# A change to a kernel

A Trainium2 kernel in raw Bass. Each change is traced through the code before it is run; then its result is given, and at the end why.

## The inputs

From the reference program:

~~~python
D_MODEL = 2048
BATCH = 1
SEQ = 256
DEPTH = 1
MLA_HEADS = 8
QK_NOPE = 128
QK_ROPE = 64
V_HEAD = 128
Q_LORA = 512
KV_LORA = 512
ROPE_THETA = 10000.0
SWA_Q_HEADS = 16
SWA_KV_HEADS = 2
SWA_GROUP = SWA_Q_HEADS // SWA_KV_HEADS
SWA_HEAD_DIM = 64
WINDOW = 128
BLOCK = 128
REL_BUCKETS = 32
REL_MAX_DIST = 128
MLP_HIDDEN = 4 * D_MODEL
EPS = 1e-6
MLA_WIDTH = MLA_HEADS * V_HEAD
SWA_WIDTH = SWA_Q_HEADS * SWA_HEAD_DIM
MIX_WIDTH = MLA_WIDTH + SWA_WIDTH
SWA_KV_WIDTH = SWA_KV_HEADS * SWA_HEAD_DIM
IN_WIDTH = Q_LORA + KV_LORA + QK_ROPE + SWA_WIDTH + 2 * SWA_KV_WIDTH
IN_SPLIT_POINTS = (
    Q_LORA,
    Q_LORA + KV_LORA,
    Q_LORA + KV_LORA + QK_ROPE,
    Q_LORA + KV_LORA + QK_ROPE + SWA_WIDTH,
    Q_LORA + KV_LORA + QK_ROPE + SWA_WIDTH + SWA_KV_WIDTH,
)
N_MEM = 256
D_MIX = D_MODEL
D_DELTA = D_MIX // 2
D_CONV = D_MIX - D_DELTA
DN_HEADS = 8
DN_HEAD_DIM = D_DELTA // DN_HEADS
DN_CONV_W = 4
DN_CHUNK = 64
CF_CONV_W = 31
XA_HEADS = 4
def setup_inputs(seed=0):
    out = dict(first_inputs(seed))
    for name, value in second_inputs(seed + 1).items():
        if name != "x":
            out[name + "_2"] = value
    return out
def setup_inputs(seed=0):
    import zlib
    import numpy as np
    out = dict(_drawn_inputs(seed))
    spreads = {}
    factors = {'q_a_norm': 6.762,
     'kv_a_norm': 4.733,
     'sinks': 5.742,
     'norm_mix_g_2': 3.559,
     'dn_norm_g_2': 8.0,
     'cf_dw_b_2': 3.141,
     'cf_ln_g_2': 19.651,
     'cf_ln_b_2': 19.602,
     'norm_xa_g_2': 8.0,
     'norm_mem_g_2': 8.0,
     'norm_mlp_g_2': 12.626,
     'norm_final_g_2': 8.004}
    for name, (base, spread) in spreads.items():
        noise = np.random.default_rng([zlib.crc32(name.encode()), seed]).standard_normal(out[name].shape)
        drawn = base * np.exp(spread * noise) if base else spread * noise
        out[name] = __import__('jax').numpy.asarray(drawn.astype(out[name].dtype))
    for name, factor in factors.items():
        out[name] = (out[name] * factor).astype(out[name].dtype)
    return out
~~~

## The kernel

This version passes the check below. Parts that the changes do not touch are left out, as marked.

~~~python
from contextlib import ExitStack
import numpy as np
import concourse.bass as bass
from concourse import mybir
P = 128
F32 = mybir.dt.float32
F32R = mybir.dt.float32r
BF16 = mybir.dt.bfloat16
I32 = mybir.dt.int32
ALU = mybir.AluOpType
ACT = mybir.ActivationFunctionType
AX = mybir.AxisListType.X
ADD, SUB, MUL, MAX, MIN = ALU.add, ALU.subtract, ALU.mult, ALU.max, ALU.min
NEG = -1.0e30
EPS = 1e-6
LOW = -87.0
D = 2048
KT = D // P
TWO_PI = 2.0 * np.pi
C1 = 6.28125
C2 = float(np.float32(np.round((TWO_PI - C1) * 2.0**22) / 2.0**22))
C3 = float(TWO_PI - C1 - C2)
MAGIC = 1.5 * 2.0**23
NW = 3
NR = 4
LEVELS = (1, 2, 4, 8, 16, 32, 64)
CONST_COLS = {}
# ... lines 28 to 48 left out
    at, cols = 0, []
# ... lines 50 to 55 left out
    def __init__(self, prog, name):
        self.prog, self.name, self.ops, self.seen = prog, name, [], {}
# ... lines 58 to 70 left out
def flat(ws):
    if ws is None:
        return
    if isinstance(ws, tuple) and len(ws) == 2 and isinstance(ws[0], str):
        yield ws
        return
    for w in ws:
        yield from flat(w)
class Prog:
    def __init__(self, nc):
        self.nc, self.count, self.owner = nc, {}, {}
        self.sync, self.pool, self.act, self.dve, self.pe = (
            Queue(self, n) for n in ("sync", "gpsimd", "scalar", "vector", "tensor"))
    def run(self, ctx):
        nc = self.nc
        sems = {n: ctx.enter_context(nc.semaphore(n)) for n in self.count}
        block = ctx.enter_context(nc.Block())
        def body(q):
            def emit(eng):
                for fn, sig, val in q.ops:
                    if fn is None:
                        eng.wait_ge(sems[sig], val)
                    elif sig is None:
                        fn(eng)
                    else:
                        fn(eng).then_inc(sems[sig], val)
            return emit
# ... lines 98 to 102 left out
class Stage:
    def __init__(self, p, name):
        self.p, self.name = p, name
    def act(self, out, in_, func, *w, **kw):
        return self.p.act.do(lambda e: e.activation(out, in_, func, **kw), w, self.name + "_a")
    def tt(self, out, a, b, op, *w):
        return self.p.dve.do(lambda e: e.tensor_tensor(out, a, b, op), w, self.name + "_v")
    def ptt(self, out, a, b, op, *w):
        return self.p.pool.do(lambda e: e.tensor_tensor(out, a, b, op), w, self.name + "_g")
    def ts(self, out, a, s1, op0, *w, s2=None, op1=None):
        if op1 is None:
            return self.p.dve.do(lambda e: e.tensor_scalar(out, a, s1, None, op0), w, self.name + "_v")
        return self.p.dve.do(lambda e: e.tensor_scalar(out, a, s1, s2, op0, op1), w, self.name + "_v")
    def stt(self, out, a, s, b, op0, op1, *w, accum_out=None):
        return self.p.dve.do(lambda e: e.scalar_tensor_tensor(out, a, s, b, op0, op1, accum_out=accum_out),
                             w, self.name + "_v")
    def red(self, out, a, op, *w):
        return self.p.dve.do(lambda e: e.tensor_reduce(out, a, AX, op), w, self.name + "_v")
    def copy(self, out, a, *w):
        return self.p.dve.do(lambda e: e.tensor_copy(out, a), w, self.name + "_v")
    def pred(self, out, mask, data, *w):
        return self.p.dve.do(lambda e: e.copy_predicated(out, mask, data), w, self.name + "_v")
    def recip(self, out, a, *w):
        return self.p.dve.do(lambda e: e.reciprocal(out, a), w, self.name + "_v")
    def vset(self, out, c, *w):
        return self.p.dve.do(lambda e: e.memset(out, c), w, self.name + "_v")
    def mm(self, out, l, r, *w, start=True, stop=True, sig=True):
        return self.p.pe.do(lambda e: e.matmul(out, l, r, start=start, stop=stop), w,
                            self.name + "_t" if sig else None)
    def tr(self, out, a, ident, *w, sig=True):
        return self.p.pe.do(lambda e: e.transpose(out, a, ident), w, self.name + "_t" if sig else None)
class Banks:
    def __init__(self, aps):
        self.aps, self.ready = aps, [(i, []) for i in range(len(aps))]
    def get(self):
        i, toks = self.ready.pop(0)
        return i, self.aps[i], toks
    def free(self, i, *toks):
        self.ready.append((i, list(toks)))
def rr(*gens):
    gens = list(gens)
    while gens:
        for g in list(gens):
            if next(g, "end") == "end":
                gens.remove(g)
        yield
def chain(*gens):
    for g in gens:
        yield from g
def one_step():
    yield
def build(nc, A, out):
    p = Prog(nc)
    base = -(-nc.sbuf_base // 64) * 64
    at = [base]
    def place(name, shape, dt, offset=None):
        n = int(np.prod(shape[1:])) * (2 if dt == BF16 else 4)
        if offset is None:
            offset = at[0]
            at[0] += -(-n // 64) * 64
        assert offset + n <= nc.sbuf_usable_end, (name, offset + n, nc.sbuf_usable_end)
        return nc.alloc_sbuf_tensor_at(name, shape, dt, offset=offset), offset
    Wt, _ = place("Wt", [P, NW, 2048], F32)
    WH, _ = place("WH", [P, NR, 1024], F32R)
    WL, _ = place("WL", [P, NR, 1024], F32R)
# ... lines 168 to 171 left out
    CST, _ = place("CST", [P, ncc], F32)
    COL1, _ = place("COL1", [P, 128], F32)
    COL2, _ = place("COL2", [P, 3], F32)
    DNW, _ = place("DNW", [P, 96], F32)
    CFW, _ = place("CFW", [P, 248], F32)
    IDB, _ = place("IDB", [P, P], BF16)
    RBB, _ = place("RBB", [P, 3, 64], BF16)
    SINK, _ = place("SINK", [P, 16], F32)
    ALOG, _ = place("ALOG", [P, 16], F32)
    CS, _ = place("CS", [P, 2, 2, 32], F32)
    SM, _ = place("SM", [P, 576], F32)
    JK, _ = place("JK", [P, 512], F32)
    ar0 = at[0]
    sm_at = [0]
    def small(n):
        a = SM[:, sm_at[0]:sm_at[0] + n]
        sm_at[0] += n
        assert sm_at[0] <= 576
        return a
    def arena(name, shape, off, dt=F32):
        return place(name, shape, dt, ar0 + off)[0]
    def inht(name, shape, off, dt=F32):
        return place(name, shape, dt, ht0 + off)[0]
    def inh(name, shape, off, dt=F32):
        return place(name, shape, dt, h0 + off)[0]
    def inxt(name, shape, off, dt=F32):
        return place(name, shape, dt, xt0 + off)[0]
    def cst(name):
        a, b = CONST_COLS[name]
        return CST[:, a:b]
    ps = [nc.alloc_psum_tensor(f"ps{i}", [P, 512], F32) for i in range(8)]
    G = [[ps[0], ps[1]], [ps[2], ps[3]]]
    banks = Banks([t[:, :] for t in ps[4:]])
    def dma(q, o, i, *w, sig):
        return q.do(lambda e: e.dma_start(o, i), w, sig, 16)
    plan, order = [], []
    def add_gemm(key, W, kts, chunks, segs=None):
        nk = kts[1] - kts[0]
        if segs is None:
            segs = [(ci, 0, nk) for ci in range(len(chunks))]
        seen, full = {}, []
        for ci, ka, kb in segs:
            first = ci not in seen
            seen[ci] = seen.get(ci, 0) + kb - ka
            full.append((ci, ka, kb, first, seen[ci] == nk))
            c0, w = chunks[ci]
            for k0 in range(kts[0] + ka, kts[0] + kb, 4):
                plan.append((W, k0, c0, w))
        order.append((key, chunks, full))
# ... lines 221 to 225 left out
    def pump():
        for g in list(bg):
            if next(g, "end") == "end":
                bg.remove(g)
    def finish_bg():
        while bg:
            pump()
# ... lines 233 to 235 left out
        W, k0, c0, w = plan[i]
# ... lines 237 to 258 left out
    st_g = Stage(p, "gemm")
    def gemm(key, X, xtok, evac):
        k, chunks, segs = order[state["gemm"]]
        assert k == key, (k, key)
        state["gemm"] += 1
        gset = {}
        for ci, ka, kb, first, last_seg in segs:
            c0, w = chunks[ci]
            if first:
                gset[ci] = state["gset"]
                state["gset"] ^= 1
            gs = gset[ci]
            tok = None
            for k2 in range(ka, kb, 2):
                i = state["half"]
                split_to(i + NR - 1)
                state["half"] += 1
                for kt in (k2, k2 + 1):
                    while xtok[kt] is None:
                        assert bg
                        pump()
                for kk in range(2):
                    kt = k2 + kk
                    wh, wl = (t[:, i % NR, kk * w:(kk + 1) * w] for t in (WH, WL))
                    start, stop = first and kt == ka, last_seg and kt == kb - 1
                    for tb in range(2):
                        o = G[gs][tb][:, 0:w]
                        xh, xl = X(0, kt)[:, tb * P:(tb + 1) * P], X(1, kt)[:, tb * P:(tb + 1) * P]
                        ready = (split_tok[i], xtok[kt], gfree[gs][tb] if start else None)
                        last = kk == 1 and tb == 1
                        st_g.mm(o, xh, wh, ready, start=start, stop=False, sig=False)
                        st_g.mm(o, xh, wl, start=False, stop=False, sig=False)
                        tok = st_g.mm(o, xl, wh, start=False, stop=stop, sig=last)
                pe_free[i] = tok
                pump()
            if last_seg:
                gfree[gs] = evac(ci, c0, w, [G[gs][tb][:, 0:w] for tb in range(2)], tok)
        return tok
    def cols(a, b):
        return [(c, min(512, b - c)) for c in range(a, b, 512)]
    up_chunks = [[(e * 1024, 512), (e * 1024 + 512, 512)] for e in range(8)]
    add_gemm("w_in", A["w_in"], (0, KT), [(1024, 512), (1536, 512), (2048, 320), (0, 512), (512, 512)])
    QKV = ["q0", "q1", "kv0", "kv1", "q2", "kv2", "kv3"]
    for key in QKV:
        c = 512 * int(key[-1])
        add_gemm(key, A["w_q_b" if key[0] == "q" else "w_kv_b"], (0, 4), [(c, 512)])
    add_gemm("w_out", A["w_out"], (0, KT), cols(0, D),
             [(0, 8, 16), (1, 8, 16), (0, 0, 8), (1, 0, 8), (2, 0, 16), (3, 0, 16)])
    def plan_mlp(tag, up, down):
        add_gemm(tag + "u0", up, (0, KT), up_chunks[0])
        for e in range(8):
            if e < 7:
                add_gemm(f"{tag}u{e + 1}", up, (0, KT), up_chunks[e + 1])
            add_gemm(f"{tag}d{e}", down, (8 * e, 8 * e + 8), cols(0, D))
    plan_mlp("m1", A["w_up"], A["w_down"])
# ... lines 314 to 318 left out
             [(0, 8, 16), (1, 8, 16), (0, 0, 8), (1, 0, 8), (2, 0, 16), (3, 0, 16)])
    add_gemm("xq", A["xa_wq_2"], (0, KT), cols(0, D))
    add_gemm("xo", A["xa_wo_2"], (0, KT), cols(0, D),
             [(0, 0, 12), (1, 0, 12), (0, 12, 16), (1, 12, 16), (2, 0, 16), (3, 0, 16)])
    plan_mlp("m2", A["mlp_w1_2"], A["mlp_w2_2"])
    c1 = CONST_COLS["le"][0]
    x_v = A["x"].rearrange("a (b p) n -> p (a b) n", p=P)
    q = p.sync
    GR = arena("GR", [112, P], 60416)
    GR2 = arena("GR2", [P, 3, P], 60928)
    PI = arena("PI", [P, 2 + 256], 62464, I32)
    RBF = arena("RBF", [P, 64], 63552)
    RB1 = arena("RB1", [P, 2, 64], 63808)
    PR = arena("PR", [2, P], 64320, I32)
    GR3 = arena("GR3", [3, P], 64832)
    GRA = arena("GRA", [16, P], 65344)
    PF = inht("PF", [P, 2 + 256], 29824)
    st0 = Stage(p, "prep")
    t_c = dma(q, CST[:, 0:c1], A["consts"][:, 0:c1], sig="ld_const")
    t_a = dma(q, GRA[:, :], A["attn_norm"].rearrange("(k p) -> k p", p=P), sig="ld_gain0")
    t_x = []
    def load_x(c):
        t_x.append(dma(q, H[:, :, c * 512:(c + 1) * 512], x_v[:, :, c * 512:(c + 1) * 512], sig=f"ld_x{c}"))
    load_x(0)
    load(0)
# ... lines 344 to 352 left out
    for name, n in rows:
        gcol[name] = 16 + r0
        r0 += n
    t_rows, t_misc, t_c2, t_late, t_rb = [], [], [], [], []
    t_z = st0.vset(RBF[:, :], 0.0)
    def gen_loads():
        dma(q, PR[0:2, :], A["positions"].rearrange("(b p) -> b p", p=P), sig="ld_misc")
# ... lines 360 to 377 left out
        yield
        dma(q, SINK[:, :], A["sinks"].partition_broadcast(P), sig="ld_late")
        dma(q, ALOG[:, 0:8], A["dn_a_log_2"].partition_broadcast(P), sig="ld_late")
        t_late.append(dma(q, ALOG[:, 8:16], A["dn_dt_bias_2"].partition_broadcast(P), sig="ld_late"))
        yield
        yield
    ident = cst("ident")
    def g1(name, kt):
        c = gcol[name] + kt
        return COL1[:, c:c + 1]
    bi, bk, bf = banks.get()
    t = st0.tr(bk[:, 0:16], GRA[:, :], ident[0:16, 0:16], bf, t_c, t_a)
    t_col0 = st0.copy(COL1[:, 0:16], bk[:, 0:16], t)
    banks.free(bi, t_col0)
    p.act.do(lambda e: e.preload_act_table_set("natural_log_exp_and_others"))
    t_cols, t_idb, t_rbb, t_pf = [], [], [], []
    def gen_prep():
        yield from gen_loads()
        bi, bk, bf = banks.get()
        st0.tr(bk[:, 0:112], GR[:, :], ident[0:112, 0:112], bf, t_rows, sig=False)
        st0.tr(bk[:, 112:208], GR2[0:96, 0, :], ident[0:96, 0:96], sig=False)
        st0.tr(bk[:, 208:332], GR2[0:124, 1, :], ident[0:124, 0:124], sig=False)
        t = st0.tr(bk[:, 332:456], GR2[0:124, 2, :], ident[0:124, 0:124])
        t_cols.extend([st0.copy(COL1[:, 16:128], bk[:, 0:112], t), st0.copy(DNW[:, :], bk[:, 112:208], t),
                       st0.copy(CFW[:, :], bk[:, 208:456], t)])
        banks.free(bi, t_cols)
        yield
        t_pr = st0.copy(GR3[0:2, :], PR[0:2, :], t_misc)
        t_pf.append(st0.copy(PF[:, 2:258], PI[:, 2:258], t_misc))
        t_idb.append(st0.copy(IDB[:, :], ident, t_c))
        a = st0.copy(RBB[:, 0, :], RBF[:, :], t_rb)
        b = st0.tt(RB1[:, 0, :], RBF[:, :], RBB[:, 0, :], SUB, a)
        yield
        bi, bk, bf = banks.get()
        t = st0.tr(bk[:, 0:3], GR3[0:3, :], ident[0:3, 0:3], t_pr, bf)
        a = st0.copy(RBB[:, 1, :], RB1[:, 0, :], b)
        b = st0.tt(RB1[:, 1, :], RB1[:, 0, :], RBB[:, 1, :], SUB, a)
        t_rbb.append(st0.copy(RBB[:, 2, :], RB1[:, 1, :], b))
        a = st0.copy(COL2[:, :], bk[:, 0:3], t)
        banks.free(bi, a)
        t_pf.append(st0.copy(PF[:, 0:2], COL2[:, 0:2], a))
        yield
    def gains(name):
        return t_col0 if name == "attn_norm" else t_cols
    def newton(st, r, x, t, scale, *w):
        a = st.ts(x, x, scale, MUL, w, s2=EPS, op1=ADD)
        b = st.stt(t, r, -0.5, r, MUL, MUL, w)
        b = st.tt(t, t, x, MUL, a, b)
        return st.stt(r, t, 1.5, r, ADD, MUL, b)
    jk = [None]
    def rsqrt_of(st, rs, ss, lv, scale, *w):
        a = st.act(lv, ss, ACT.Ln, w, t_c, scale=scale, bias=cst("eps"))
        a = st.act(rs, lv, ACT.Exp, a, scale=-0.5)
        return newton(st, rs, ss, lv, scale, a)
    def square_sum(st, src, dst, *w):
        jk[0] = st.act(JK[:, 0:src.shape[-1]], src, ACT.Square, w, jk[0], accum_out=dst)
        return jk[0]
    class Norm:
        def __init__(self, name, src, kts, gain, dst, done, row_gain=None, squared=False):
            self.st, self.src, self.kts, self.gain, self.dst, self.done = Stage(p, name), src, kts, gain, dst, done
            self.n, self.row_gain, self.squared = kts // 4, row_gain, squared
            self.sums = [small(2 * self.n).rearrange("p (b c) -> p b c", b=2) for _ in range(1 + (row_gain is not None))]
            self.ss, self.lv, self.rs, self.r1 = (small(2) for _ in range(4))
            self.sq, self.seen, self.tok = [], 0, None
        def chunk(self, c, toks, dfree=None):
# ... lines 443 to 476 left out
        def scale(self):
# ... lines 478 to 490 left out
            return a
        def ready(self):
            while self.tok is None:
                assert bg
                pump()
            return self.tok
    def h_chunk(tb, c):
        return H[:, tb, c * 512:(c + 1) * 512]
    def xt(part, kt):
        return XT[:, part, kt, :]
    def ht(part, kt):
        return HT[:, part, kt, :]
    def split2(st, hi, lo, src, *w):
        a = st.act(hi, src, ACT.Copy, *w)
        return st.tt(lo, src, hi.bitcast(F32), SUB, a, *w)
# ... lines 506 to 512 left out
    PC = arena("PC", [P, 2, 1024], 8192 - 8192)
    PS = arena("PS", [P, 2, 1344], 8192)
    BIAS = arena("BIAS", [P, 16, 2, P], 18944)
    CT = arena("CT", [P, 2, 8, 256], 35328, F32R)
    KD = arena("KD", [P, 2, 2, 2, 64], 51712)
    KRT = arena("KRT", [P, 256], 53760)
    RT = arena("RT", [P, 4, 256], 54784)
    TMP = arena("TMP", [P, 2, P], 58880)
    CC = inht("CC", [P, 64, 33], 16384, BF16)
    OH = inht("OH", [P, 64, 32], 20608, BF16)
    OHT = inht("OHT", [P, 2, 1024], 24704, BF16)
    ND = inht("ND", [P, 2, P], 28800)
    stb = Stage(p, "bias")
    t_bias = [None]
    def gen_angles():
        st = Stage(p, "rope0")
        ang, n, nh, nl, r, c = (RT[:, i // 2, (i % 2) * 128:(i % 2) * 128 + 64].rearrange("p (b k) -> p b k", b=2)
                                for i in range(6))
        for tb in range(2):
# ... lines 532 to 553 left out
    def gen_bias():
        st = stb
        a = st.ts(ND[:, 0, :], PF[:, 2:130], -1.0, MUL, t_pf, s2=PF[:, 0:1], op1=ADD)
        b = st.ts(ND[:, 1, :], PF[:, 2:130], -1.0, MUL, s2=PF[:, 1:2], op1=ADD)
        c = st.ts(TMP[:, 0, :], PF[:, 130:258], -1.0, MUL, s2=PF[:, 1:2], op1=ADD)
        b = st.pred(ND[:, 1, :], cst("ge").bitcast(I32), TMP[:, 0, :], b, c, t_c2)
        a = st.ts(ND[:, :, :], ND[:, :, :], 0.0, MAX, a, b)
        yield
        oht_free = None
        ends = [None, None]
        todo = [(blk, hf) for blk in range(2) for hf in range(2)]
        def above(k, *w):
            blk, hf = todo[k]
            nd = ND[:, blk, hf * 64:hf * 64 + 64].unsqueeze(2).to_broadcast([P, 64, 33])
            thr = cst("bounds").unsqueeze(1).to_broadcast([P, 64, 33])
            return st.tt(CC[:, :, :], nd, thr, ALU.is_ge, a, w)
        def onehot(c, free):
            return st.tt(OH[:, :, :], CC[:, :, 0:32], CC[:, :, 1:33], SUB, c, free)
        c = above(0)
        yield
        o = onehot(c, None)
        yield
        yield from gen_angles()
        for k, (blk, hf) in enumerate(todo):
            ev = []
            for g2 in range(2):
                bi, bk, bf = banks.get()
                bb = bk.bitcast(BF16)
                for g in range(8):
                    k0 = (g2 * 8 + g) * 4
                    t = st.tr(bb[:, g * P:(g + 1) * P], OH[:, k0:k0 + 4, :].rearrange("p k j -> p (k j)"),
                              IDB[:, :], o, bf, t_idb, sig=(g == 7))
                e = st.act(OHT[:, g2, :], bb, ACT.Copy, t, oht_free)
                ev.append(e)
                banks.free(bi, e)
            oh_free = t
            if k < 3:
                c = above(k + 1, o)
            yield
            for g2 in range(2):
                bi, bk, bf = banks.get()
                for g in range(8):
                    for part in range(3):
                        t = st.mm(bk[:, g * 64:(g + 1) * 64], OHT[:, g2, g * P:(g + 1) * P], RBB[:, part, :],
                                  ev[g2], bf, t_rbb, start=(part == 0), stop=(part == 2),
                                  sig=(g == 7 and part == 2))
                oht_free = t
                k0 = hf * 64 + g2 * 32
                dst = BIAS[:, :, blk, k0:k0 + 32].rearrange("p h k -> p k h")
                src = bk.rearrange("p (k h) -> p k h", h=16)
                if blk == 0:
                    e = st.tt(dst, src, cst("negq")[:, k0:k0 + 32].unsqueeze(2).to_broadcast([P, 32, 16]), ADD, t)
                else:
                    e = st.act(dst, src, ACT.Copy, t)
                banks.free(bi, e)
                ends[blk] = e
                if g2 == 0 and k < 3:
                    o = onehot(c, oh_free)
                yield
        t_bias[0] = ends
    tok_p = {}
    def ev_win(ci, c0, w, acc, tok):
        st = Stage(p, "evwin")
        res = []
        ci = (ci + 2) % 5
        for tb in range(2):
            dst = PC[:, tb, c0:c0 + w] if ci < 2 else PS[:, tb, c0 - 1024:c0 - 1024 + w]
            pre = n_in.ready()
            e = (st.act(dst, acc[tb], ACT.Copy, tok, pre, scale=n_in.rs[:, 0:1]) if tb == 0
                 else st.ts(dst, acc[tb], n_in.rs[:, 1:2], MUL, tok, pre))
# ... lines 624 to 628 left out
    tok_c = [[None] * 4, [None] * 4]
    n_c = [Norm(f"ln_c{ci}", lambda tb, c, o=512 * ci: PC[:, tb, o:o + 512], 4, nm,
                lambda part, kt, o=4 * ci: CT[:, part, o + kt, :], tok_c[ci])
           for ci, nm in enumerate(("q_a_norm", "kv_a_norm"))]
    Q = inht("Q", [P, 2, 1536], 0)
    KV = inht("KV", [P, 2, 2048], 12288)
    st2 = Stage(p, "rope")
    st3 = Stage(p, "swa")
    QST = inh("QST", [P, 8, 256], 0)
    KTD = inh("KTD", [P, 2, 256], 8192)
    PTS2 = [[inh(f"PTS0{i}", [P, 2, 3, P], 10240 + 3072 * i) for i in range(2)],
            [arena("PTS10", [P, 2, 3, P], 68096), inht("PTS11", [P, 2, 3, P], 28672)]]
    S = arena("S", [P, 2, 2, 4, P], 59904)
    t_win = [None]
    tok_q, tok_kv = {}, {}
    t_kr, t_swa = [None], [None]
    def rope(x1, x2, nh, *w):
        c, sn = (CS[:, i, :, :].unsqueeze(2).to_broadcast([P, 2, nh, 32]) for i in range(2))
        t = [RT[:, i, 0:64 * nh].rearrange("p (b h k) -> p b h k", b=2, h=nh) for i in range(4)]
        a = [st2.tt(t[0], x1, c, MUL, w, t_cs[0]), st2.tt(t[1], x2, sn, MUL),
             st2.tt(t[2], x2, c, MUL), st2.tt(t[3], x1, sn, MUL)]
        st2.tt(x1, t[0], t[1], SUB, a)
        return st2.tt(x2, t[2], t[3], ADD, a)
    def gen_swa():
        st = st3
        while (4, 1) not in tok_p or n_in.tok is None:
            yield
        hfree = [tok_x, n_in.sq]
        kr = PS[:, :, 0:64].unsqueeze(2)
        r = rope(kr[:, :, :, 0:32], kr[:, :, :, 32:64], 1, tok_p[(2, 0)], tok_p[(2, 1)])
        yield
        bi, bk, bf = banks.get()
        for tb in range(2):
            t = st.tr(bk[0:64, tb * P:(tb + 1) * P], PS[:, tb, 0:64], ident, r, bf)
        t_kr[0] = st.copy(KRT[0:64, :], bk[0:64, 0:256], t)
        banks.free(bi, t_kr[0])
        yield
        kc = []
        for tb in range(2):
            for g in range(2):
                src = PS[:, tb, 1088 + 64 * g:1152 + 64 * g].unsqueeze(1).to_broadcast([P, 2, 64])
                kc.append(st.copy(KD[:, tb, g, :, :], src, tok_p[(4, 0)], tok_p[(4, 1)]))
        bi, bk, bf = banks.get()
        for g in range(2):
            for tb in range(2):
                t = st.tr(bk[:, g * 256 + tb * P:g * 256 + (tb + 1) * P],
                          KD[:, tb, g, :, :].rearrange("p a d -> p (a d)"), ident, kc, bf)
        t_k = st.act(KTD[:, :, :].rearrange("p g t -> p (g t)"), bk, ACT.Copy, t, hfree)
        banks.free(bi, t_k)
        yield
        t_q = {}
        for pr in range(4):
            bi, bk, bf = banks.get()
            for i in range(2):
                for tb in range(2):
                    c = 64 + 128 * (2 * pr + i)
                    t = st.tr(bk[:, i * 256 + tb * P:i * 256 + (tb + 1) * P], PS[:, tb, c:c + 128], ident, bf,
                              [tok_p[(ci, tb)] for ci in (2, 3, 4)])
            t_q[pr] = st.act(QST[:, 2 * pr:2 * pr + 2, :].rearrange("p a t -> p (a t)"), bk, ACT.Copy, t, hfree)
            banks.free(bi, t_q[pr])
            if pr % 2:
                yield
        for _ in rr(swa_heads(0, t_q, t_k), swa_heads(1, t_q, t_k)):
            yield
        t_swa[0] = [tok_y[13], tok_y[15]]
    def swa_heads(par, t_q, t_k):
        st = Stage(p, f"swa{par}")
        mx, ms, es, sm_, rd = (small(8) for _ in range(5))
        s_free = pt_free = t_free = None
        PTS = PTS2[par]
        spare = [t_cols, t_rbb, t_pf, t_col0, t_bias[0], [n_in.sq, tok_x]]
        if par:
            for _ in range(4):
                yield
        sb = S[:, par, :, :, :]
        v = sb.rearrange("p b h k -> p (b h) k")
        for hg in (par, par + 2):
            g = hg // 2
            ready = []
            for i in range(4):
                h = 4 * hg + i
                pb, tile = (h % 2) * 64, h // 2
                bi, bk, bf = banks.get()
                q0 = QST[pb:pb + 64, tile, :]
                kk = KTD[pb:pb + 64, g, :]
                st.mm(bk[:, 0:128], q0[:, 0:128], kk[:, 0:128], t_q[tile // 2], t_k, bf, sig=False)
                t = st.mm(bk[:, 128:384], q0[:, 128:256], kk[:, 0:256])
                a = st.stt(sb[:, 0, i, :], bk[:, 0:128], 0.125, BIAS[:, h, 0, :], MUL, ADD, t, spare, s_free)
                b = st.stt(sb[:, 1, i, :], bk[:, 128:256], 0.125, BIAS[:, h, 1, :], MUL, ADD)
                c = st.stt(TMP[:, par, :], bk[:, 256:384], 0.125, BIAS[:, h, 1, :], MUL, ADD, t_free)
                t_free = d = st.pred(sb[:, 1, i, :], cst("ge").bitcast(I32), TMP[:, par, :], b, c)
                banks.free(bi, c)
                ready += [a, d]
                if i % 2:
                    yield
            sk = SINK[:, 4 * hg:4 * hg + 4].unsqueeze(1).to_broadcast([P, 2, 4])
            m3 = mx.rearrange("p (b h) -> p b h", b=2)
            a = st.red(mx, v, MAX, ready)
            a = st.tt(m3, m3, sk, MAX, a, t_late)
            c = st.tt(ms.rearrange("p (b h) -> p b h", b=2), sk, m3, SUB, a)
            b = st.ts(mx, mx, -1.0, MUL, a)
            yield
            e2 = st.act(es, ms, ACT.Exp, c)
            e1 = []
            for i in range(8):
                e1.append(st.act(v[:, i, :], v[:, i, :], ACT.Exp, b, bias=mx[:, i:i + 1], accum_out=sm_[:, i:i + 1]))
                if i % 4 == 3:
                    yield
            d = st.tt(sm_, sm_, es, ADD, e1, e2)
            d = st.recip(rd, sm_, d)
            n = st.tt(v, v, rd.unsqueeze(2).to_broadcast([P, 8, P]), MUL, d)
            yield
            yield
            ev = []
            for tb in range(2):
                bi, bk, bf = banks.get()
                for i in range(4):
                    t = st.tr(bk[:, i * P:(i + 1) * P], sb[:, tb, i, :], ident, n, bf, sig=(i == 3))
                for i in range(2):
                    bv = bk[:, 256 * i:256 * i + 256].rearrange("p (h q) -> p h q", h=2)
                    if tb == 0:
                        ev.append(st.act(PTS[i][:, :, 0, :], bv, ACT.Copy, t, pt_free, spare))
                    else:
                        for j, mk in ((1, "gt"), (2, "le")):
                            ev.append(st.tt(PTS[i][:, :, j, :], bv, cst(mk).unsqueeze(1).to_broadcast([P, 2, P]), MUL, t,
                                            pt_free, spare))
                banks.free(bi, ev)
            s_free = t
            yield
            while t_win[0] is None:
                yield
            bi, bk, bf = banks.get()
            for i in range(4):
                h = 4 * hg + i
                pb = (h % 2) * 64
                o = bk[pb:pb + 64, (i // 2) * 256:(i // 2) * 256 + 256]
                v0, v1 = (PS[:, tb, 1216 + 64 * g:1280 + 64 * g] for tb in range(2))
                st.mm(o, v0, PTS[i // 2][:, i % 2, 0:2, :].rearrange("p a q -> p (a q)"), ev, bf, stop=False, sig=False)
                t = st.mm(o[:, 128:256], v1, PTS[i // 2][:, i % 2, 2, :], start=False)
            pt_free = t
            kt = 8 + 2 * hg
            hi, lo = (XT[:, part, kt:kt + 2, :].rearrange("p a t -> p (a t)") for part in range(2))
            tok_y[kt] = tok_y[kt + 1] = split2(st, hi, lo, bk, t, t_win)
# ... lines 772 to 774 left out
    def gen_rope(c):
        yield
        h0 = (0, 2, 5)[c]
        nh = (2, 3, 3)[c]
        qv = Q[:, :, 192 * h0:192 * (h0 + nh)].rearrange("p b (h d) -> p b h d", h=nh)
        t_rope[c] = rope(qv[:, :, :, 128:160], qv[:, :, :, 160:192], nh, tok_q[c], t_kr[0])
        yield
    t_rope = [None] * 3
    def ev_tok(key):
        st = Stage(p, "ev" + key)
        c, isq = int(key[-1]), key[0] == "q"
        dst, norm = (Q, n_c[0]) if isq else (KV, n_c[1])
        def evac(ci, c0, w, acc, tok):
            res = []
            while not isq and t_bias[0] is None:
                pump()
            w_ = [tok, t_bias[0] if not isq else None, norm.ready()]
            for tb in range(2):
                d = dst[:, tb, c0:c0 + w]
                res.append(st.act(d, acc[tb], ACT.Copy, w_, scale=norm.rs[:, 0:1]) if tb == 0
                           else st.ts(d, acc[tb], norm.rs[:, 1:2], MUL, w_))
            (tok_q if isq else tok_kv)[c] = res
            if isq:
                bg.insert(0, gen_rope(c))
            return res
        return evac
# ... lines 801 to 804 left out
    SC = float((128 + 64) ** -0.5)
    a0 = CONST_COLS["zero"][0]
    begun = [False] * 8
    def gen_mla(h):
        st = Stage(p, f"mla{h % 6}")
        u = h % 6
        B = HB[u]
        mx, nm, sm_, rd = (small(2) for _ in range(4))
        hq = (0, 0, 1, 1, 1, 2, 2, 2)[h]
        while (t_swa[0] is None or h // 2 not in tok_kv or t_rope[hq] is None or (h and not begun[h - 1])
               or (h >= 6 and hb_free[u] is None)):
            yield
        last = [t_swa[0], n_c[0].tok, n_c[1].tok, tok_c, hb_free[u]]
        tq, tkv = [tok_q[(192 * h) // 512], tok_q[hq]], tok_kv[h // 2]
        bi, bk, bf = banks.get()
        for tb in range(2):
            st.tr(bk[:, tb * P:(tb + 1) * P], Q[:, tb, 192 * h:192 * h + 128], ident, bf, tq, sig=False)
        for tb in range(2):
            t = st.tr(bk[0:64, 256 + tb * P:256 + (tb + 1) * P], Q[:, tb, 192 * h + 128:192 * h + 192], ident,
                      t_rope[hq], sig=(tb == 1))
        e1 = st.act(B["QN"][:, :], bk[:, 0:256], ACT.Copy, t, last)
        e3 = st.act(B["QR"][0:64, :], bk[0:64, 256:512], ACT.Copy, t, last)
        banks.free(bi, e3)
        bi, bk, bf = banks.get()
        for tb in range(2):
            t = st.tr(bk[:, tb * P:(tb + 1) * P], KV[:, tb, 256 * h:256 * h + 128], ident, tkv, bf, sig=(tb == 1))
        e2 = st.copy(B["KN"][:, :], bk[:, 0:256], t, last)
        banks.free(bi, e2)
        yield
        begun[h] = True
        bi, bk, bf = banks.get()
        for o, qs, ks in ((bk[:, 0:128], 0, 128), (bk[:, 128:384], 128, 256)):
            st.mm(o, B["QN"][:, qs:qs + 128], B["KN"][:, 0:ks], e1, e2, bf, stop=False, sig=False)
            t = st.mm(o, B["QR"][0:64, qs:qs + 128], KRT[0:64, 0:ks], e3, t_kr[0], start=False)
        pp = B["PP"]
        a = st.stt(pp[:, 0:128], bk[:, 0:128], SC, cst("negq"), MUL, ADD, t, last)
        b = st.stt(pp[:, 128:384], bk[:, 128:384], SC, CST[:, a0:a0 + 256], MUL, ADD)
        banks.free(bi, b)
        a = st.red(mx[:, 0:1], pp[:, 0:128], MAX, a)
        b = st.red(mx[:, 1:2], pp[:, 128:384], MAX, b)
        c = st.ts(nm, mx, -1.0, MUL, a, b)
        yield
        a = st.act(pp[:, 0:128], pp[:, 0:128], ACT.Exp, c, bias=nm[:, 0:1], accum_out=sm_[:, 0:1])
        b = st.act(pp[:, 128:384], pp[:, 128:384], ACT.Exp, bias=nm[:, 1:2], accum_out=sm_[:, 1:2])
        yield
        c = st.recip(rd, sm_, a, b)
        a = st.ts(pp[:, 0:128], pp[:, 0:128], rd[:, 0:1], MUL, c)
        b = st.ts(pp[:, 128:384], pp[:, 128:384], rd[:, 1:2], MUL, c)
        yield
        bi, bk, bf = banks.get()
        for j in range(3):
            t = st.tr(bk[:, j * P:(j + 1) * P], pp[:, j * P:(j + 1) * P], ident, a, b, bf, sig=(j == 2))
        e = st.act(B["PT"][:, :], bk[:, 0:384], ACT.Copy, t, last)
        banks.free(bi, e)
        yield
        bi, bk, bf = banks.get()
        v0, v1 = (KV[:, tb, 256 * h + 128:256 * h + 256] for tb in range(2))
        st.mm(bk[:, 0:256], v0, B["PT"][:, 0:256], e, bf, stop=False, sig=False)
        t = st.mm(bk[:, 128:256], v1, B["PT"][:, 256:384], start=False)
        hb_free[u] = t
        tok_y[h] = split2(st, XT[:, 0, h, :], XT[:, 1, h, :], bk[:, 0:256], t, t_win)
        banks.free(bi, tok_y[h])
        yield
    bg.append(chain(gen_prep(), gen_bias(), gen_swa()))
    t_win[0] = gemm("w_in", xt, tok_x, ev_win)
    for key in QKV:
        if key == "q2":
            bg.extend(gen_mla(i) for i in range(8))
        gemm(key, lambda part, kt, o=0 if key[0] == "q" else 4: CT[:, part, o + kt, :],
             tok_c[0 if key[0] == "q" else 1], ev_tok(key))
    while t_swa[0] is None:
        pump()
    t_hx = dma(p.sync, H[:, :, :], x_v, t_swa[0], sig="ld_x")
    def ev_h(name, norm=None, scaled=None):
        st = Stage(p, name)
        def evac(ci, c0, w, acc, tok):
            res = []
            for tb in range(2):
                d = H[:, tb, c0:c0 + w]
                if scaled is None:
                    res.append(st.tt(d, d, acc[tb], ADD, tok, t_hx))
                else:
                    res.append(st.stt(d, d, scaled.r1[:, tb:tb + 1], acc[tb], MUL, ADD, tok, scaled.tok))
            if norm is not None:
                bg.append(norm.chunk(ci, list(res)))
            return res
        return evac
    def next_norm(name, gain, dst, **kw):
        done = [None] * KT
        return Norm(name, h_chunk, KT, gain, dst, done, **kw)
    n_m1 = next_norm("lnm1", "mlp_norm", ht, squared=True)
    t_wo = gemm("w_out", xt, tok_y, ev_h("evwo", n_m1))
    def mlp(tag, norm, X, HB_, ev_last):
        U = arena(f"U{tag}", [P, 3, 2, 512], 16384)
# ... lines 899 to 902 left out
        st = Stage(p, f"hid{tag}")
        n = [0]
        def hid(part, b, kt):
            return HB_[:, part, 8 * b + kt, :]
# ... lines 907 to 925 left out
            def evac(ci, c0, w, acc, tok):
                u = n[0] % 3
                n[0] += 1
                toks, res = [], []
                for tb in range(2):
                    r = st.act(U[:, u, tb, :], acc[tb], ACT.Relu, tok, u_free[u], norm.ready(),
                               scale=norm.r1[:, tb:tb + 1])
                    s = st.stt(U2[:, u, tb, :], acc[tb], 0.0, U[:, u, tb, :], MAX, MUL, r, u_free[u])
                    toks.append(s)
                    res.append(s)
                bg.append(turn(u, e, ci, toks, free))
                return res
# ... lines 938 to 946 left out
    MEM = arena("MEM", [P, 2, D], 40960)
    FN = arena("FN", [P, D], 0)
# ... lines 949 to 957 left out
    GA = arena("GA", [P, 2, 1024], 0)
    CP = arena("CP", [P, 8, 286], 8256)
    GE = arena("GE", [P, 2, 512], 17408)
    AC = arena("AC", [P, 8, 256], 21504)
    QB = arena("QB", [P, 2, 512], 0)
    QC = arena("QC", [P, 4, 259], 4096)
    QA = [arena("QA0", [P, 4, 256], 17408), arena("QA1", [P, 4, 256], 59392)]
    QE = [arena("QE0", [P, 4, 256], 29696), arena("QE1", [P, 4, 256], 54272)]
    QE2 = arena("QE2", [P, 2, 512], 29696)
    PRD = [arena(f"PRD{i}", [P, 4, 256], 63488 + 4096 * i) for i in range(2)]
    KTn = arena("KTn", [P, 8, 256], 33792)
    QTn = arena("QTn", [P, 8, 256], 41984)
    VT = arena("VT", [P, 2, 8, P], 50176)
    ZZ = arena("ZZ", [P, 2, 1024], 0)
    Z = [ZZ[:, :, 512 * i:512 * i + 512] for i in range(2)]
    XS = [inht(f"XS{i}", [P, 8, P], (i // 4) * 16384 + (i % 4) * 4096) for i in range(8)]
    E0 = arena("E0", [P, 8, P], 17408)
    LNA = arena("LNA", [P, 8, 256], 8256)
    LNR = arena("LNR", [P, 256], 58368)
    KVS = arena("KVS", [P, 2, 512], 29696)
    BA = small(32).rearrange("p (b c) -> p b c", b=2)
# ... lines 979 to 986 left out
    free = {"ge": None, "qe2": None, "qb": None, "qc": None, "qa": qa_free, "qe": qe_free}
# ... lines 988 to 1016 left out
        def add(u, g, a):
            cs = slice(4 * g, 4 * g + 4)
            u_free[u] = stc.tt(AC[:, cs, :], AC[:, cs, :], PRD[u][:, :, :], ADD, a, t_conv[cs])
            t_conv[cs] = [u_free[u]] * 4
# ... lines 1021 to 1034 left out
    def g_at(name):
        return gcol[name]
    def qkv(kind, c, e, n):
        st = stq
        u, v = (0, 1, 0, 1, 0, 1)[n], (0, 1, 0, 1, 0, 0)[n]
        A_, E_ = QA[u], QE[v]
# ... lines 1041 to 1106 left out
        def put(tb, o, x, *w):
            return (stm.act(o, x, ACT.Copy, w, scale=n_mix.rs[:, 0:1]) if tb == 0
                    else stm.ts(o, x, n_mix.rs[:, 1:2], MUL, w))
        for tb in range(2):
# ... lines 1111 to 1138 left out
    def memx_all():
        n_mem.ready()
        return memx, n_mem.tok
    def start_conv():
        t = stm.vset(QC[:, :, 0:3], 0.0, free["qc"])
        t_pad2[0] = t
        bg.append(chain(conv31(), gen_ln()))
        yield
    kx, vx = (nc.dram_tensor(n, [2 * P, D], F32).ap().rearrange("(b p) n -> p b n", p=P) for n in ("kx", "vx"))
    def gates():
        st = Stage(p, "gates")
# ... lines 1150 to 1167 left out
        bi, bk, bf = banks.get()
# ... lines 1169 to 1181 left out
        st = Stage(p, "cln")
        fl = lambda t: t[:, :, :].rearrange("p c t -> p (c t)")
        bi, bk, bf = banks.get()
# ... lines 1185 to 1191 left out
        bi, bk, bf = banks.get()
# ... lines 1193 to 1236 left out
    def gen_delta():
        st = Stage(p, "delta")
        be, gv, gc, eg, nbeg = (GT[n] for n in ("be", "gv", "gc", "eg", "nbeg"))
        DT, AT, QK, M, MT, BT, KB0, KB1 = XS
        PP, KB = E0, [KB0, KB1]
        s1_tok = [None, None]
        prev = [t_mixg, t_gt, tok_k, tok_qn, tok_v, qa_free, qe_free]
        def h3(bk):
            return bk.rearrange("p (h c) -> p h c", h=4)
        def bc(v, n=8):
            return v.unsqueeze(2).to_broadcast([P, n, P])
        def mk(name, n=8):
            return cst(name).unsqueeze(1).to_broadcast([P, n, P])
        def decay(b, *w):
            return st.tt(M[:, :, :], bc(gv[:, b, :]), mk("le"), MUL, w)
# ... lines 1252 to 1423 left out
        st = Stage(p, f"out{b}")
# ... lines 1425 to 1448 left out
        st = Stage(p, "turn_o")
# ... lines 1450 to 1462 left out
    ZT = arena("ZT", [P, 2, 512], 59392)
    def sigm_steps(st, o, x, *w):
        t = st.act(o, x, ACT.Abs, *w)
        t = st.act(o, o, ACT.Exp, t, scale=-1.0)
        t = st.act(o, o, ACT.Ln, t, bias=cst("ones")[:, 0:1])
        yield
        t = st.stt(o, x, 0.0, o, MIN, SUB, t)
        yield
        return st.act(o, o, ACT.Exp, t)
    def gen_z():
        st = Stage(p, "silu_z")
        for _ in range(8):
            yield
        for b in range(2):
            for i in range(2):
                a = yield from sigm_steps(st, ZT[:, i, :], Z[i][:, b, :], tok_z[i], t_zs[(i, 0)] if b else None)
                yield
                t_zs[(i, b)] = st.tt(Z[i][:, b, :], Z[i][:, b, :], ZT[:, i, :], MUL, a)
                yield
# ... lines 1482 to 1487 left out
    def ev_spill(dst, name, toks):
        def evac(ci, c0, w, acc, tok):
            res = [st_kv.act(KVS[:, 0, :], acc[0], ACT.Copy, tok, t_st[0], free["qe"], scale=n_mem.rs[:, 0:1]),
                   st_kv.ts(KVS[:, 1, :], acc[1], n_mem.rs[:, 1:2], MUL, tok, t_st[0], free["qe"])]
            t_st[0] = dma(p.sync, dst[:, :, c0:c0 + w], KVS[:, :, :], res, sig=name)
            toks[ci] = t_st[0]
            return res
        return evac
# ... lines 1496 to 1500 left out
    XV = arena("XV", [P, 2, D], 0)
    XKT = arena("XKT", [P, KT, 256], 16384)
    XKB = arena("XKB", [P, 2, D], 32768)
# ... lines 1504 to 1511 left out
        for _ in range(8):
# ... lines 1513 to 1529 left out
    QX = arena("QX", [P, 2, 2, 512], 32768)
    QXT = arena("QXT", [P, 2, 4, 256], 40960)
    PX = arena("PX", [P, 2, 2, 256], 49152)
    PXT = arena("PXT", [P, 2, 2, 256], 53248)
# ... lines 1534 to 1536 left out
    XSC = float(512.0 ** -0.5)
    def head(h, e):
        st = stx
        u = h % 2
        mx, sm_, rd = small(2), small(2), small(2)
# ... lines 1542 to 1554 left out
        bi, bk, bf = banks.get()
        for tb in range(2):
# ... lines 1557 to 1570 left out
        bi, bk, bf = banks.get()
# ... lines 1572 to 1591 left out
    def ev_xq(ci, c0, w, acc, tok):
        u = ci % 2
        assert None not in t_xk
        tok = [tok, n_xa.ready(), xkb_free[0]]
        res = [stx.act(QX[:, u, 0, :], acc[0], ACT.Copy, tok, qx_free[u], scale=n_xa.rs[:, 0:1]),
               stx.ts(QX[:, u, 1, :], acc[1], n_xa.rs[:, 1:2], MUL, tok, qx_free[u])]
        bg.append(head(ci, res))
        return res
# ... lines 1600 to 1602 left out
    FG = arena("FG", [P, D], 0)
    t_fg = dma(p.sync, FG[:, :], A["norm_final_g_2"].partition_broadcast(P), t_xo, sig="ld_fg")
    FO = arena("FO", [P, 2, D], 40960)
# ... lines 1606 to 1608 left out
        def __init__(self):
            self.sums, self.sq = small(8).rearrange("p (b c) -> p b c", b=2), []
            self.toks = [[None] * 4, [None] * 4]
        def __call__(self, ci, c0, w, acc, tok):
            res = []
            for tb in range(2):
                d = H[:, tb, c0:c0 + w]
                r = st_l.tt(d, d, acc[tb], ADD, tok)
                self.sq.append(square_sum(st_l, d, self.sums[:, tb, ci:ci + 1], r))
                res.append(r)
            for tb in range(2):
                self.toks[tb][ci] = st_l.tt(FO[:, tb, c0:c0 + w], H[:, tb, c0:c0 + w], FG[:, c0:c0 + w], MUL, res,
                                            t_xo, t_fg)
            return res
# ... lines 1623 to 1630 left out
        for tb in range(2):
# ... lines 1632 to 1644 left out
NAMES = ["x", "positions", "rel_bias", "attn_norm", "w_in", "q_a_norm", "w_q_b", "kv_a_norm", "w_kv_b", "sinks",
# ... lines 1646 to 1649 left out
LAYERED = {"x", "rel_bias", "final_norm", "mem_2", "norm_final_g_2"}
def kernel(**inputs):
# ... lines 1652 to 1661 left out
    for name, a in arrays.items():
        aps[name[3:]] = nc.dram_tensor(name, a.shape, mybir.dt.from_np(a.dtype), kind="ExternalInput").ap()
    out = nc.dram_tensor("out_0", (1, 256, D), F32, kind="ExternalOutput").ap()
# ... lines 1665 to 1668 left out
~~~

## The check

Each version is built for the chip and then run in the instruction-level simulator with its race detector on. The run must end, and the outputs must be finite and agree with the reference within bounds. A version can fail by a data race, a semaphore race, a deadlock, NaN or inf, wrong values, a read of memory that it has not written, or a refusal by the build. The simulator fills memory that was never written with NaN and refuses most reads of bytes that still belong to an earlier tile.

## Change 1, to the kernel above

~~~diff
--- before.py
+++ after.py
@@ -298,7 +298,7 @@
         return [(c, min(512, b - c)) for c in range(a, b, 512)]
     up_chunks = [[(e * 1024, 512), (e * 1024 + 512, 512)] for e in range(8)]
     add_gemm("w_in", A["w_in"], (0, KT), [(1024, 512), (1536, 512), (2048, 320), (0, 512), (512, 512)])
-    QKV = ["q0", "q1", "kv0", "kv1", "q2", "kv2", "kv3"]
+    QKV = ["q0", "q1", "q2", "kv0", "kv1", "kv2", "kv3"]
     for key in QKV:
         c = 512 * int(key[-1])
         add_gemm(key, A["w_q_b" if key[0] == "q" else "w_kv_b"], (0, 4), [(c, 512)])
@@ -694,7 +694,7 @@
     def swa_heads(par, t_q, t_k):
         st = Stage(p, f"swa{par}")
         mx, ms, es, sm_, rd = (small(8) for _ in range(5))
-        s_free = pt_free = t_free = None
+        s_free = pt_free = None
         PTS = PTS2[par]
         spare = [t_cols, t_rbb, t_pf, t_col0, t_bias[0], [n_in.sq, tok_x]]
         if par:
@@ -704,23 +704,27 @@
         v = sb.rearrange("p b h k -> p (b h) k")
         for hg in (par, par + 2):
             g = hg // 2
-            ready = []
+            own = [banks.get() for _ in range(3)]
             for i in range(4):
                 h = 4 * hg + i
                 pb, tile = (h % 2) * 64, h // 2
-                bi, bk, bf = banks.get()
                 q0 = QST[pb:pb + 64, tile, :]
                 kk = KTD[pb:pb + 64, g, :]
-                st.mm(bk[:, 0:128], q0[:, 0:128], kk[:, 0:128], t_q[tile // 2], t_k, bf, sig=False)
-                t = st.mm(bk[:, 128:384], q0[:, 128:256], kk[:, 0:256])
-                a = st.stt(sb[:, 0, i, :], bk[:, 0:128], 0.125, BIAS[:, h, 0, :], MUL, ADD, t, spare, s_free)
-                b = st.stt(sb[:, 1, i, :], bk[:, 128:256], 0.125, BIAS[:, h, 1, :], MUL, ADD)
-                c = st.stt(TMP[:, par, :], bk[:, 256:384], 0.125, BIAS[:, h, 1, :], MUL, ADD, t_free)
-                t_free = d = st.pred(sb[:, 1, i, :], cst("ge").bitcast(I32), TMP[:, par, :], b, c)
-                banks.free(bi, c)
-                ready += [a, d]
-                if i % 2:
-                    yield
+                for j, (qs, ks) in enumerate(((0, 0), (1, 0), (1, 1))):
+                    t = st.mm(own[j][1][:, i * P:(i + 1) * P], q0[:, qs * P:(qs + 1) * P], kk[:, ks * P:(ks + 1) * P],
+                              t_q[tile // 2], t_k, own[j][2], sig=(i == 3))
+            h4 = slice(4 * hg, 4 * hg + 4)
+            s0, s1, s2 = (o[1].rearrange("p (h k) -> p h k", h=4) for o in own)
+            c = st.act(sb[:, 1, :, :], s1, ACT.Copy, t, spare, s_free)
+            a = st.stt(sb[:, 0, :, :], s0, 0.125, BIAS[:, h4, 0, :], MUL, ADD, t, spare, s_free)
+            banks.free(own[0][0], a)
+            banks.free(own[1][0], c)
+            yield
+            d = st.pred(sb[:, 1, :, :], cst("ge").bitcast(I32).unsqueeze(1).to_broadcast([P, 4, P]), s2, c, t)
+            banks.free(own[2][0], d)
+            b = st.stt(sb[:, 1, :, :], sb[:, 1, :, :], 0.125, BIAS[:, h4, 1, :], MUL, ADD, d)
+            ready = [a, b]
+            yield
             sk = SINK[:, 4 * hg:4 * hg + 4].unsqueeze(1).to_broadcast([P, 2, 4])
             m3 = mx.rearrange("p (b h) -> p b h", b=2)
             a = st.red(mx, v, MAX, ready)
@@ -736,9 +740,11 @@
                     yield
             d = st.tt(sm_, sm_, es, ADD, e1, e2)
             d = st.recip(rd, sm_, d)
-            n = st.tt(v, v, rd.unsqueeze(2).to_broadcast([P, 8, P]), MUL, d)
-            yield
-            yield
+            n = []
+            for tb in range(2):
+                n.append(st.tt(v[:, 4 * tb:4 * tb + 4, :], v[:, 4 * tb:4 * tb + 4, :],
+                               rd[:, 4 * tb:4 * tb + 4].unsqueeze(2).to_broadcast([P, 4, P]), MUL, d))
+                yield
             ev = []
             for tb in range(2):
                 bi, bk, bf = banks.get()
@@ -868,7 +874,7 @@
     bg.append(chain(gen_prep(), gen_bias(), gen_swa()))
     t_win[0] = gemm("w_in", xt, tok_x, ev_win)
     for key in QKV:
-        if key == "q2":
+        if key == "kv1":
             bg.extend(gen_mla(i) for i in range(8))
         gemm(key, lambda part, kt, o=0 if key[0] == "q" else 4: CT[:, part, o + kt, :],
              tok_c[0 if key[0] == "q" else 1], ev_tok(key))
~~~

### Trace

1. The hunks in order.
 - `QKV` becomes q0, q1, q2, kv0, kv1, kv2, kv3. It drives both `add_gemm` and the `gemm` loop.
 - `swa_heads` loses `t_free`.
 - The score block takes three PSUM banks `own`, four heads each. ACT copies s1 to `sb[:, 1]`, DVE computes `sb[:, 0]` from s0, `pred` takes s2 straight from PSUM, then one `stt` adds the bias. `TMP` drops out, and own[2] is held over one yield.
 - The normalising multiply splits into two, with a yield after each.
 - `gen_mla` generators join `bg` before kv1 instead of before q2.

2. Does the weight plan still match? `assert k == key` compares `order` with the call order, and both come from the same list. q2 has c=1024, w=512, ending at 1536, the width of `Q`.

3. Is anything of q2 used too early? Its evac waits on `norm.ready()` of n_c[0] and writes `Q` at 4096 to 6144 of each 6144-byte token-block row. `Q` spans 0 to 12288 of HT, while CC starts at 16384. It therefore needs no `t_bias`, unlike KV at 12288 to 28672, for which `while not isq and t_bias[0] is None: pump()` stands. `gen_rope(2)` covers heads 5 to 7, whose rotary columns begin at 960+128=1088, all inside q2, so `tok_q[2]` is enough. It reads `t_cs[0]` and `t_kr[0]` at trace time. q0 and q1 keep their places, and `gen_rope(2)` is traced after `gen_rope(0)`, whose timing is unchanged. Setting `t_kr[0]` to None would remove one wait. The RT reads inside a call carry tokens `a`. gen_angles' users of RT are partly unprinted; `t_cs[0]` is the wait for them.

4. Does `gen_mla` start safely? Its loop holds until `t_swa[0]`, `h // 2` in `tok_kv` and `t_rope[hq]` exist. Head 0 needs kv0, evacuated before kv1. Head 5 needs tok_q[1] and tok_q[2], both present. Three gemms remain after the extension, as before. `small` is called four times per generator, as before, so the total is unchanged.

5. Can `banks.get()` meet an empty list? There are four banks. par 0 takes three, frees own[0] and own[1], and yields with one held. par 1 starts four yields later. In the worst overlap one bank is held by the other parity and three are taken: four exactly. Other printed generators (gen_rope, gen_bias, gen_swa, gen_mla) free before they yield. Norm's `chunk` and `scale` are left out, so whether they hold a bank over a yield is unseen and not counted. Each token returned by `get` belongs to an instruction already queued, so no cyclic wait arises from the held bank.

6. Run the score loop for hg=0. i=0: h=0, pb=0, tile 0; products (0,0), (1,0), (1,1) go to columns 0:128 of own[0], own[1], own[2]. i=1: pb=64, columns 128:256. i=3: h=3, tile 1, columns 384:512, which ends the bank at 2 KiB. For hg=3, the last head is h=15, tile 7, `t_q[3]`, g=1. Each matmul has start=True by default and accumulates nothing, so clearing the bank's written bits harms no earlier column's data.

7. Is the final `t` sufficient? sig is set for j=0,1,2 at i=3, all on one stage semaphore from PE. `t` is the third increment. The Trainium skill's TensorE page says matmuls complete in program order, so own[0] and own[1] are complete too, and the wait value can be met only by these three.

8. Row tiles: heads alternate pb 0 and 64, so own[0] now receives writes from two different row tiles with no wait between. Previously each head had its own bank. The Trainium skill's PSUM page states that different row tiles must not access one bank at the same time, and that this raises a collision. Can they coincide? Order on PE: i0j0 own[0], i0j1 own[1], i0j2 own[2], all on rows 0-63; then i1j0 own[0] on rows 64-127. Starts are monotone. i1j0 cannot start before i0j2, which sits on the same rows as i0j1 and so follows its 128-column stream; by then i0j0 has had at least one full matmul time for its roughly 128-cycle drain. Neighbours that overlap, i0j2 and i1j0, use different banks. The same spacing of three holds for own[1] and own[2]. Bytes are disjoint throughout. The spacing closes it in time, but no semaphore does; a detector that demands one would object. This stays an open risk.

9. Who touches the banks afterwards? own[0] is read by DVE `a`, freed with a. own[1] is read by ACT `c`, freed with c. own[2] is read by DVE `d`, freed with d. ACT and DVE may run together, but on different banks.

10. First write of `sb[:, 1]` moves to ACT. S lies at 59904 to 68096 over GR, GR2, PI, RBF, RB1, PR, GR3 and GRA. `c` carries `spare` itself: t_cols, t_rbb, t_pf, t_col0, t_bias[0], n_in.sq and tok_x. On the second trip `s_free` is the last transpose (tb=1), which itself waited on both normalising writes. That orders ACT behind every earlier reader.

11. `d` waits on c and t; `b` waits on d; BIAS is ready because `a`, earlier on DVE, waited on spare with t_bias. `a` needs no c: it writes `sb[:, 0]`. The red takes [a, b]. Removed `t_free` guarded only TMP, now unused here.

12. Values: unselected entries hold q1·k0 and selected ones q1·k1, both then scaled by 0.125 with `BIAS[:, h, 1, :]` added. That equals the old select of two finished sums. s0 keeps block 0.

13. Operand rules: the predicated copy has an SBUF mask broadcast to [P,4,128] and fp32 data in PSUM; that is one PSUM tensor input, which DVE allows. Output is SBUF. The in-place `stt` has both SBUF inputs at partition 0. BIAS slice [P,4,128] matches `sb[:, 1]`.

14. Normalising: tb=0 covers rows 0:4 of v and rd 0:4, tb=1 covers 4:8; both wait on d. The transposes receive the list `n`, so both halves are awaited. The yield between does not expose a half, because v is private to the parity.

15. Weighing: no certain fault appears. The riskiest new access is the unsynchronised sharing of one bank by row tiles 0 and 64, closed only by program order with three banks in rotation; if it is flagged, it would be as a PSUM conflict. Second is a builder failure from bank exhaustion by an unseen holder. The ACT write into S is closed by `t, spare, s_free`. The forecast is a pass, with the row-tile sharing as the main doubt.

Verdict before the run: it passes the check (chance of passing: 69 in 100).

### Result

The version failed with a data race.

~~~text
PsumBankConflict: PSUM bank conflict (core 0): PE WRITE(ps5) and the earlier PE WRITE(ps5) both use PSUM bank 5, partitions 0-31, and nothing orders them: the earlier instruction is PE instruction #701 and engine PE is only synchronized with PE instructions through #684. PSUM collision: two Tensor Engine matmuls from different row tiles (stationary operands at SBUF partitions 0 and 64, tiling mode 64x128) write the same PSUM bank quadrant (partitions 0-127 and 0-127) without ordering. The PE array runs different row tiles of one tiling mode concurrently; on trn2 this is NRT error 1004 (PSUM_COLLISION) at 4 or more fp32 columns per matmul and silently wrong sums at 1-2 columns.
Prior Instruction I-11038 :  PE Matmult wait:S[swa_a]>=2 out=[dt.float32@ps5_set:[[512, 128], [1, 128]]] in=[dt.float32@KTD_91_set:[[512, 64], [1, 128]], dt.float32@QST_90_set:[[2048, 64], [1, 128]]] start_tensor_calc=True stop_tensor_calc=True tile_size=(64, 128) tile_position=(0, 0) 
Current Instruction I-11043 :  PE Matmult out=[dt.float32@ps5_set+128:[[512, 128], [1, 128]]] in=[dt.float32@KTD_91_set+32768:[[512, 64], [1, 128]], dt.float32@QST_90_set+131072:[[2048, 64], [1, 128]]] start_tensor_calc=True stop_tensor_calc=True tile_size=(64, 128) tile_position=(64, 0) 
~~~

## Trying a fix

Step 8 found it: #701, `tile_position=(0, 0)`, and I-11043, `tile_position=(64, 0)`, both write ps5; PE is synchronized only through #684. A repair that keeps the shared banks must supply completion between row tiles. Grouping heads 0, 2 before 1, 3 needs one wait per group and keeps three banks.

~~~diff
--- before.py
+++ after.py
@@ -706,5 +706,5 @@
             g = hg // 2
             own = [banks.get() for _ in range(3)]
-            for i in range(4):
+            for i in (0, 2, 1, 3):
                 h = 4 * hg + i
                 pb, tile = (h % 2) * 64, h // 2
@@ -713,5 +713,5 @@
                 for j, (qs, ks) in enumerate(((0, 0), (1, 0), (1, 1))):
                     t = st.mm(own[j][1][:, i * P:(i + 1) * P], q0[:, qs * P:(qs + 1) * P], kk[:, ks * P:(ks + 1) * P],
-                              t_q[tile // 2], t_k, own[j][2], sig=(i == 3))
+                              t_q[tile // 2], t_k, own[j][2], t if (i, j) == (1, 0) else None, sig=(i >= 2))
             h4 = slice(4 * hg, 4 * hg + 4)
             s0, s1, s2 = (o[1].rearrange("p (h k) -> p h k", h=4) for o in own)
~~~

The first matmul on rows 64 to 127 waits for the third signalled product of i=2, so every row-tile-0 write in the three banks has completed. Heads keep their columns, and i=3 still gives the final token. Each trip adds three increments from the same ordered queue, with no cyclic wait. The remaining doubt is a later fault that the first stop hid, in the copy into `S` or the reordered `q2`; both look ordered, so a pass is likely. Chance of passing: 85 in 100.

The patched version passed the check.

The run confirms that one wait between the groups satisfies the check; the patched version was not run on a chip. The patch cures the fault by real completion order: `t` at (1, 0) covers all six earlier products. The code by which a queue turns its own token into a wait is among the left-out lines, so that this wait is emitted is inferred from the pass. It gives up overlap between heads 2 and 1 at that switch, waiting for `own[2]` too, although `own[0]` is written first. The three-bank score block and the rest of the change stay.

## Why change 1 failed

The deciding rule is in the Trainium skill's PSUM page: different row tiles may not access one bank at the same time, and software must order them. Disjoint columns do not help. Before the change each head had its own bank, so one `pb` served each bank, and its next user waited on `bf`, freed with `c`. Whether a chip would be harmed is not shown here: the page measured error 1004 at 4 or more fp32 columns, and these have 128.

The trace in hindsight. Step 8 went wrong in its weighing. It named the exact pair and cited the rule, then wrote "The spacing closes it in time, but no semaphore does". The check asks whether something orders the two writes, and the two matmuls between them are no wait. The spacing was also no proof of completion: the TensorE page that step 7 cites gives a single warm bf16 matmul (398 + N)/2.4 ns, while these operands are fp32, and it lets different row tiles start only about 4 ns apart. The lack of a wait was readable: for i=1 the operands of `st.mm` wait only on `t_q[tile // 2], t_k, own[j][2]`, and none of these stands for the i=0 write. Step 15 inherited the error and ranked the missing order as a doubt. The bank exhaustion of step 5 did not arise, and the patched version, with the same three banks, passed.

To carry over. When a change packs several heads or slices into one PSUM bank, compare the start partitions of all stationary operands that write that bank; if they put two matmuls of one tiling mode on different row tiles and the outputs share a 32-partition quadrant of the bank, demand that a wait, direct or through another engine, or an explicit drain orders the writes, and accept neither program order nor spacing in time.
